# A change to a kernel

A Trainium2 kernel in raw Bass. Each change is traced through the code before it is run; then its result is given, and at the end why.

## The inputs

From the reference program:

~~~python
D_MODEL = 1024
BATCH = 1
SEQ = 512
DEPTH = 2
D_FF = 4 * D_MODEL
NORM_EPS = 1e-6
N_EVEN = (DEPTH + 1) // 2
N_ODD = DEPTH // 2
GDN_HEADS = 8
GDN_HEAD_DIM = 64
GDN_WIDTH = GDN_HEADS * GDN_HEAD_DIM
GDN_CONV = 4
GDN_CHUNK = 64
SC_WIDTH = D_MODEL - GDN_WIDTH
SC_CONV = 3
EVEN_IN = 4 * GDN_WIDTH + 2 * GDN_HEADS + 3 * SC_WIDTH
NSA_HEADS = 16
NSA_HEAD_DIM = D_MODEL // NSA_HEADS
NSA_KV_GROUPS = 4
NSA_HPG = NSA_HEADS // NSA_KV_GROUPS
NSA_KV_WIDTH = NSA_KV_GROUPS * NSA_HEAD_DIM
CMP_BLOCK = 32
CMP_STRIDE = 16
CMP_HIDDEN = 256
SEL_BLOCK = 64
N_SELECT = 16
WINDOW = 512
Q_BLOCK = 128
ODD_IN = NSA_HEADS * NSA_HEAD_DIM + 6 * NSA_KV_WIDTH + 3 * NSA_HEADS
ROPE_THETA = 500000.0
ROPE_DIM = NSA_HEAD_DIM // 4
N_HEADS = D_MODEL // 128
QK_NOPE_DIM = 64
QK_ROPE_DIM = 32
QK_HEAD_DIM = QK_NOPE_DIM + QK_ROPE_DIM
V_HEAD_DIM = 64
ATTN_WIDTH = N_HEADS * V_HEAD_DIM
Q_LORA_RANK = D_MODEL // 4
KV_LORA_RANK = D_MODEL // 4
ROPE_THETA_2 = 10000.0
N_BRANCHES = 2
def setup_inputs(seed=0):
    out = dict(first_inputs(seed))
    for name, value in second_inputs(seed + 1).items():
        if name != "x":
            out[name + "_2"] = value
    return out
def setup_inputs(seed=0):
    import zlib
    import numpy as np
    out = dict(_drawn_inputs(seed))
    spreads = {}
    factors = {'mix_norm': 4.146,
     'mlp_norm': 5.125,
     'final_norm': 5.281,
     'ev_o_norm': 8.0,
     'od_cmp_pos': 3.553,
     'norm_g_2': 4.035,
     'q_latent_g_2': 8.0,
     'kv_latent_g_2': 8.0,
     'w_uq_2': 3.502,
     'q_head_g_2': 8.0,
     'k_head_g_2': 8.0,
     'b_merge_2': 7.545}
    for name, (base, spread) in spreads.items():
        noise = np.random.default_rng([zlib.crc32(name.encode()), seed]).standard_normal(out[name].shape)
        drawn = base * np.exp(spread * noise) if base else spread * noise
        out[name] = jnp.asarray(drawn.astype(out[name].dtype))
    for name, factor in factors.items():
        out[name] = (out[name] * factor).astype(out[name].dtype)
    return out
~~~

## The kernel

This version passes the check below. Parts that the changes do not touch are left out, as marked.

~~~python
import numpy as np
from concourse import mybir
F32 = mybir.dt.float32
F32R = mybir.dt.float32r
BF16 = mybir.dt.bfloat16
ACT = mybir.ActivationFunctionType
ALU = mybir.AluOpType
AX = mybir.AxisListType.X
P = 128
T = 512
D = 1024
KT = D // P
# ... lines 13 to 23 left out
MLA_H, MLA_QK, MLA_NOPE, MLA_ROPE = 8, 96, 64, 32
FG = 4
FK = T // 2 // P
ROPE_SWAP = np.roll(np.arange(MLA_ROPE), MLA_ROPE // 2)
# ... lines 28 to 58 left out
def rope_rows(theta, rot, base, width):
    f4 = np.float32
    half = rot // 2
    inv = (f4(theta) ** (-np.arange(half, dtype=f4) / f4(half))).astype(f4)
    ang = np.arange(T, dtype=f4)[None, :] * inv[:, None]
    cos, sin, part = np.ones((P, T), f4), np.zeros((P, T), f4), np.zeros((P, P), f4)
    for r0 in range(base, P, width):
        for i in range(half):
# ... lines 67 to 71 left out
            part[b, a], part[a, b] = -1.0, 1.0
    return cos, sin, part
def constant_arrays():
    f4 = np.float32
    eye, i, j = np.eye(P, dtype=f4), np.arange(P)[None, :], np.arange(P)[:, None]
    common = np.concatenate([eye, np.ones((P, P), f4)], 1)
    phase0 = np.concatenate([
        (i // 64 == j // 64).astype(f4), (j <= i).astype(f4), np.where(i >= j, f4(0), f4(NEG))], 1)
    cos, sin, rot = rope_rows(500000.0, NSA_ROT, 0, NSA_ROT)
    t = np.arange(T).reshape(NT, P).T[:, :, None]
    c = np.arange(N_CMP)[None, None, :]
    cmp_mask = np.where((c * 16 + 31 <= t) & (c < N_CMP - 1), f4(0), f4(NEG)).reshape(P, -1)
    phase1 = np.concatenate([np.where(i <= j, f4(0), f4(NEG)), cmp_mask, rot, cos, sin], 1)
# ... lines 85 to 88 left out
    phase2 = np.concatenate([np.cos(ang) * norm, -np.sin(ang) * norm, cos, sin, (i // 64 == j // 64).astype(f4),
# ... lines 90 to 92 left out
def stream_of(inp):
    blocks = []
    def pad(w, cols):
        return np.pad(w, ((0, 0), (0, cols - w.shape[1])))
    def add(tiles):
        tiles = list(tiles)
        assert len(tiles) % TILES == 0
        for n in range(0, len(tiles), TILES):
            blocks.append(np.concatenate(tiles[n:n + TILES], 1))
    def out_major(w):
        return [w[k:k + P, m:m + P] for m in range(0, w.shape[1], P) for k in range(0, w.shape[0], P)]
    def in_major(w):
        return [w[k:k + P, m:m + P] for k in range(0, w.shape[0], P) for m in range(0, w.shape[1], P)]
    def mlp(layer):
        up, down = inp["w_up"][layer], inp["w_down"][layer]
        for q in range(FF_PARTS):
            add(out_major(up[:, q * D:(q + 1) * D]))
            add(out_major(down[q * D:(q + 1) * D]))
    w = inp["ev_w_in"][0]
    ab = np.zeros((D, AB_ROWS), w.dtype)
    ab[:, 0:GDN_H], ab[:, 32:32 + GDN_H] = w[:, 2048:2056], w[:, 2056:2064]
    blocks.append(pad(np.concatenate([ab[k:k + P] for k in range(0, D, P)], 1), TILES * P))
    for first in (512, 0, 1024, 1536):
        add(out_major(w[:, first:first + 512]))
    for m in range(4):
        for first in (2064 + 512, 2064 + 1024, 2064):
            add(out_major(w[:, first + m * P:first + (m + 1) * P]))
    w = inp["ev_w_out"][0]
    add(out_major(w[512:]))
    add(out_major(w[:512]))
    mlp(0)
    w = inp["od_w_in"][0]
    order = [d for h in NSA_HEADS for d in range(h * NSA_D, (h + 1) * NSA_D)]
    q_order = [h * NSA_D + d for n, h in enumerate(NSA_HEADS) for d in NSA_ROWS[n % 2]]
    k_order = [g * NSA_D + d for g in range(NSA_G) for d in NSA_ROWS[g % 2]]
    gate = [3 * h + branch for branch in range(3) for h in NSA_HEADS]
    kc, vc, ks, vs, kw, vw = [w[:, 1024 + 256 * n:1280 + 256 * n] for n in range(6)]
    add(out_major(pad(w[:, 2560:2608][:, gate], P)))
    add(out_major(kc))
    add(out_major(vc))
    hidden = [out_major(inp[f"od_cmp_{name}_w1"][0]) for name in ("k", "v")]
    for key, half in NSA_FRONT:
        if key[0] == "cmp1":
            at = 16 * key[2] + 8 * half
            add(hidden[key[1]][at:at + 8])
        else:
            tile = {"q": w[:, q_order], "ks": ks[:, k_order]}[key[0]][:, key[1] * P:key[1] * P + P]
            add(out_major(tile))
    add(out_major(ks[:, k_order][:, P:]))
    add(out_major(kw[:, k_order]))
    add(in_major(np.concatenate([vs, vw], 1)))
    add(out_major(inp["od_w_out"][0][order]))
    mlp(1)
    ang = 2 * np.pi * (np.arange(T)[:, None] * np.arange(T)[None, :] % T) / T
    dft_even, dft_odd = np.cos(ang).astype(np.float32), np.sin(ang).astype(np.float32)
    dft_odd[0] = dft_even[T // 2]
    for l in range(LAYERS2):
        w = inp["w_in_2"][l]
        cq, ckv, kpe, za, uf, zf, ga, gf = np.split(w, np.cumsum([256, 256, 32, 512, 512, 512, 1024]), axis=1)
        kpe = np.concatenate([np.zeros((D, MLA_NOPE), w.dtype), kpe, kpe[:, ROPE_SWAP]], 1)
        for part in (ckv, cq, kpe, uf):
            add(out_major(part))
# ... lines 155 to 162 stand in the diff
        add(b for k in range(FK) for part in (dft_even, dft_odd) for b in in_major(part[k * P:(k + 1) * P]))
        pa, pf = out_major(inp["w_attn_proj_2"][l]), out_major(inp["w_fourier_proj_2"][l])
        for m in range(KT):
            add(out_major(ga[:, m * P:(m + 1) * P]))
            add(out_major(gf[:, m * P:(m + 1) * P]))
            add(pa[4 * m:4 * m + 4] + pf[4 * m:4 * m + 4])
        add(out_major(inp["w_out_2"][l]))
    return np.ascontiguousarray(np.stack(blocks))
def parameter_array(inp):
    out = np.zeros((P, PARAMS_N), np.float32)
    def put(name, a, n=0):
        at = PARAMS[name][0] + n
        out[:a.shape[0], at:at + a.shape[1]] = a
    def tiles(v):
        return v.reshape(-1, P).T
    out[:, PARAMS["eps"][0]] = EPS
    out[:, PARAMS["eps_qk"][0]] = MLA_QK * EPS
    for l in range(2):
        put("mix_norm", tiles(inp["mix_norm"][l]), l * KT)
        put("mlp_norm", tiles(inp["mlp_norm"][l]), l * KT)
    put("final_norm", tiles(inp["final_norm"]))
    put("conv", inp["ev_qkv_conv"][0].reshape(4, 12, P).transpose(2, 1, 0).reshape(P, 48))
    put("sc_conv", inp["ev_sc_conv"][0].reshape(3, 4, P).transpose(2, 1, 0).reshape(P, 12))
    put("o_norm", np.tile(inp["ev_o_norm"][0], 2)[:, None])
    put("a_log", inp["ev_a_log"][0][:, None])
    put("dt_bias", inp["ev_dt_bias"][0][:, None])
    out[0:GDN_H, PARAMS["ab_sign"][0]], out[32:32 + GDN_H, PARAMS["ab_sign"][0]] = 1, -1
    put("cmp_pos", inp["od_cmp_pos"][0].reshape(16, P).T)
    for k in range(2):
        put("cmp_k_w2", inp["od_cmp_k_w2"][0][k * P:(k + 1) * P][:, NSA_ROWS[0] + NSA_ROWS[1]], k * P)
        put("cmp_v_w2", inp["od_cmp_v_w2"][0][k * P:(k + 1) * P], k * NSA_D)
    for l in range(LAYERS2):
        put("norm2", tiles(inp["norm_g_2"][l]), l * KT)
        put("q_latent", tiles(inp["q_latent_g_2"][l]), l * 2)
        put("kv_latent", tiles(inp["kv_latent_g_2"][l]), l * 2)
        gain = inp["q_head_g_2"][l]
        put("q_nope", np.tile(gain[0:MLA_NOPE], 2)[:, None], l)
        put("q_pe", np.tile(gain[MLA_NOPE:], 4)[:, None], l)
        put("q_swap", np.tile(gain[MLA_NOPE + ROPE_SWAP], 4)[:, None], l)
        gain = inp["k_head_g_2"][l]
        put("k_head", np.concatenate([gain, gain[MLA_NOPE + ROPE_SWAP]])[:, None], l)
        put("k_nope", np.tile(inp["k_head_g_2"][l][0:MLA_NOPE], 2)[:, None], l)
# ... lines 205 to 234 left out
    if key[0] in ("kk1", "kk2", "qk"):
        return [(key[0], 2 * key[1] + s) for s in range(2)]
    if key[0] in ("y5", "d5"):
# ... lines 238 to 248 left out
def plan_core():
    block, bank, split, beside, early = {}, {}, {}, {}, set()
    uses, fills, turn, at = [0] * 8, [0] * 8, [0, 0], 0
    def use(key, pool):
        b = pool * GEMM_BANKS + turn[pool] % 4
        turn[pool] += 1
        take(key, b, key in early or pool == 1 and key[0] not in ("lat", "hs2", "kpe"))
    def take(key, b, announced=True):
# ... lines 257 to 262 left out
    def gemm(keys, blocks, pool=0, apart=False):
        nonlocal at
        if apart:
            early.update(keys[:-1])
        for key in keys:
            block[key] = (at, at + blocks - 1)
            use(key, pool)
        at += blocks
# ... lines 271 to 273 left out
        for key in keys:
# ... lines 275 to 279 left out
    def each(name, *rest, n):
        for m in range(n):
            gemm([(name, *rest, m)], 1)
# ... lines 283 to 289 left out
    gemm([("ab",)], 1)
    for t, tile in enumerate(GDN_TILES):
        gemm([tile], 1)
# ... lines 293 to 301 left out
    for m in range(0, KT, 2):
        gemm([("outb", m), ("outb", m + 1)], 1, apart=True)
# ... lines 304 to 313 left out
    for m in range(0, KT, 2):
        gemm([("out", 0, m), ("out", 0, m + 1)], 1, apart=True)
    mlp(0)
    norm(2)
    gemm([("gl_gates",)], 1)
    each("kc", n=2)
    each("vc", n=2)
    splits(*[("kc", kv, i) for kv in range(2) for i in range(2)])
    for key, half in NSA_FRONT:
        if half:
            block[key] = (block[key][0], at)
            at += 1
        else:
            gemm([key], 1)
    scratch("rcol")
    scratch("gateT")
    gemm([("ks", 1)], 1)
    scratch("kcb")
    scratch("vcb")
    each("kw", n=2)
    gemm([("v", tt) for tt in range(NT)], 4)
    for qt in range(NT):
        scratch("sc", qt)
        for i in ROPE_QUERIES.get(qt, ()):
            scratch("rope", i)
    for keys in BESIDE_V:
        for key in keys:
            scratch(*key)
    for j in range(8):
        take(("o1", j), 2 + j % 2, False)
    for n in range(len(NSA_ITEMS)):
        take_pair(("s1", n), (4, 0)[n % 2])
        take_pair(("t1", n), 6)
    each("out", 1, n=KT)
    mlp(1)
    norm("final")
    for l in range(LAYERS2):
        norm(4 + l)
        each("ckv", l, n=2)
        each("cq", l, n=2)
        gemm([("kpe", l, 0)], 1, pool=1)
        each("uf", l, n=4)
        for which in (1, 0):
# ... lines 357 to 364 stand in the diff
            scratch("hs2", l, "k", i)
        scratch("hs2", l, "q")
        each("za", l, n=4)
        each("zf", l, n=4)
        for j in range(4):
            take(("o2", l, j), j % 2, False)
            splits(("oa", l, j))
        for n in range(len(MLA_ITEMS)):
            take_pair(("s2", l, n), (2, 4)[n % 2])
            take_pair(("t2", l, n), 6)
        for k in range(FK):
            for g in range(FG):
                scratch("dd", l, g, k)
        gemm([("f", l, g) for g in range(FG)], FK, apart=True)
        splits(*[("of", l, g) for g in range(FG)])
        for m in range(KT):
            each("ga", l, m, n=1)
            each("gf", l, m, n=1)
            gemm([("ya2", l, m), ("yf2", l, m)], 1, apart=True)
            splits(("m", l, m))
        each("out2", l, n=KT)
    return block, bank, split, beside, early, at
class Core:
    pass
def place(nc, c):
    at = (nc.sbuf_base + 63) // 64 * 64
    top = nc.sbuf_usable_end
    def put(name, shape, offset, dtype=F32):
        size = (4 * int(np.prod(shape[1:])) + 31) // 32 * 32
        assert offset + size <= top, (name, offset + size - top)
        return nc.alloc_sbuf_tensor_at(name, shape, dtype, offset=offset), offset + size
    c.x, at = put("x", [P, KT, T], at)
    c.raw, at = put("raw", [P, RING, TILES * P], at)
    c.w_hi, at = put("w_hi", [P, RING, TILES * P], at, F32R)
    c.w_lo, at = put("w_lo", [P, RING, TILES * P], at, F32R)
    c.stage, at = put("stage", [P, 3, T], at)
    c.common, at = put("common", [P, COMMON_N], at)
    c.params, at = put("params", [P, PARAMS_N], at)
# ... lines 403 to 487 left out
    c.cn_hi, o = put("cn_hi", [P, 4, T], o, F32R)
    c.cn_lo, o = put("cn_lo", [P, 4, T], o, F32R)
# ... lines 490 to 493 left out
    c.q2_r, _ = put("q2_r", [P, MLA_H, T], o, F32R)
    c.q2, o = put("q2", [P, MLA_H, T], o)
# ... lines 496 to 502 left out
    c.q_root, _ = put("q_root", [P, NT, MLA_H], o + 2048)
# ... lines 504 to 606 left out
def program_tensor(pe, nc, c, block, bank, split, beside, early):
# ... lines 608 to 624 left out
    def read(key):
        b, n, _ = bank[key]
        pe.wait_ge(c.bank_read[b], n + 1)
# ... lines 628 to 631 left out
    def gemm(key, x_hi, x_lo, tile0=0, needs=None, cols=T, view=None, beside=None, width=P):
        out = claim(key)[0:width, 0:cols]
        if view:
            out = view(out)
        for k in range(len(x_hi)):
            b, t = block[key][0] + (tile0 + k) // TILES, (tile0 + k) % TILES
            if k == 0 or t == 0:
                pe.wait_ge(c.w_lo_ready, b + 1)
            if needs:
                needs(k)
            w = slice(t * width, t * width + width)
            ins = three(out, c.w_hi[:, b % RING, w], c.w_lo[:, b % RING, w], x_hi[k], x_lo[k],
                        k == 0, k == len(x_hi) - 1)
            if t == TILES - 1:
                ins.then_inc(c.block_used, 1)
            elif key in early and k == len(x_hi) - 1:
                ins.then_inc(fill(key), 1)
            if beside:
                beside(k)
    def token_major(keys, x_hi, x_lo, n_in, needs=None, beside=None):
        outs = [claim(key) for key in keys]
        first, last = block[keys[0]]
        for k in range(n_in):
# ... lines 655 to 657 left out
            if needs:
                needs(k)
# ... lines 660 to 668 left out
    def sum_squares(key, over, n=1, rows=P):
# ... lines 670 to 682 left out
    def parted(*key, first=0):
        return lambda k: pe.wait_ge(c.split_lo, split[(*key, first + k)] + 1)
    h_hi, h_lo = tiles(c.h_hi), tiles(c.h_lo)
    a_hi, a_lo = tiles(c.a_hi), tiles(c.a_lo)
    def mlp(layer):
        n = 2 * layer + 1
        for q in range(FF_PARTS):
            for m in range(KT):
                gemm(("up", layer, q, m), h_hi, h_lo, needs=parted("h", n) if q == m == 0 else None)
                if q == m == 0:
                    norm_sum(n)
            for m in range(KT):
                gemm(("down", layer, q, m), a_hi, a_lo, needs=parted("a", layer, q) if m == 0 else None)
    gemm(("ab",), h_hi, h_lo, needs=parted("h", 0), width=AB_ROWS)
# ... lines 697 to 815 left out
    for t, tile in enumerate(GDN_TILES):
        gemm(tile, h_hi, h_lo, beside=beside_tile(t))
# ... lines 818 to 821 left out
    def short_half(m):
        gemm(("outb", m), a_hi[4:8], a_lo[4:8], tile0=4 * (m % 2), needs=parted("yb") if m == 0 else None)
# ... lines 824 to 873 left out
    for m in range(KT):
        gemm(("out", 0, m), a_hi[0:4], a_lo[0:4], tile0=4 * (m % 2), needs=solved if m == 0 else None)
    mlp(0)
    gemm(("gl_gates",), h_hi, h_lo, needs=parted("h", 2))
    norm_sum(2)
    def block_hidden(key, half):
# ... lines 880 to 882 left out
        if not half:
            parted("kc", kv)(1)
# ... lines 885 to 892 left out
    for name in ("kc", "vc"):
        for i in range(2):
            gemm((name, i), h_hi, h_lo)
    for key, half in NSA_FRONT:
        if key[0] == "cmp1":
            block_hidden(key, half)
        else:
            gemm(key, h_hi, h_lo)
# ... lines 901 to 917 left out
    gemm(("ks", 1), h_hi, h_lo)
# ... lines 919 to 940 left out
    for qt in range(NT):
# ... lines 942 to 944 left out
        if qt < 2:
            gemm(("kw", qt), h_hi, h_lo)
# ... lines 947 to 988 left out
            n = i - 3
            j, qt, brs = NSA_ITEMS[n]
            if n % len(NSA_STEPS) == 0:
                outs[j] = claim(("o1", j))
                for s, o_rows in enumerate(halves_of):
                    r = slice(32 * ((2 * j + s) % 4), 32 * ((2 * j + s) % 4) + 32)
                    mm(outs[j][o_rows, :], c.vcb[r, 2 * (j // 4) + s, :], c.pcT[r, j // 2, :], start=True, stop=False)
            read(("t1", n))
            last = n % len(NSA_STEPS) == NSA_LAST
            for b, br in enumerate(brs):
                for kt in range(qt + 1):
                    for s, o_rows in enumerate(halves_of):
                        v0, at = br * 256 + (2 * (j // 4) + s) * 64, (b * (qt + 1) + kt) * P
                        ins = mm(outs[j][o_rows, qt * P:qt * P + P], c.v[:, kt, v0:v0 + 64], c.probT[:, n % 4, s, at:at + P],
                                 start=False, stop=last and kt == qt)
            if last:
                ins.then_inc(c.attn_out, 1)
    for m in range(KT):
        gemm(("out", 1, m), a_hi, a_lo, needs=(lambda k: read(("o1", k))) if m == 0 else None)
    mlp(1)
    k2 = {n: c.phase2[:, a:a + w] for n, (a, w) in PHASE2.items()}
    for l in range(LAYERS2):
        for name, n in (("ckv", 2), ("cq", 2), ("kpe", 1), ("uf", 4)):
            for i in range(n):
                gemm((name, l, i), h_hi, h_lo, needs=parted("h", 4 + l) if name == "ckv" and i == 0 else None)
                if name == "ckv" and i == 0:
                    norm_sum(5 if l else "final")
                if l == 0 and name == "cq" and i == 1:
                    norm_sum(4)
                if name == "uf" and i == 1:
                    for which in (1, 0):
                        sum_squares(("lat", l, which), ones, 2)
        rope_rows_in = slice(MLA_NOPE, MLA_QK)
        out = claim(("hs2", l, "rope"))
        pe.wait_ge(c.sq_ready, sums[0] + 1)
        mm(out[:, :], ones[rope_rows_in, :], c.sq[rope_rows_in, sums[0] % 2, :], start=True, stop=True).then_inc(c.sq_used, 1)
        sums[0] += 1
        cn_hi, cn_lo = tiles(c.cn_hi, 4), tiles(c.cn_lo, 4)
        for i in range(4):
# ... lines 1028 to 1035 stand in the diff
        def query_sums(first, last):
            if not q_sums:
                q_sums.append(claim(("hs2", l, "q"))[:, 0:NT * MLA_H].rearrange("p (n h) -> p n h", n=NT))
            for i in range(first, last):
                at = sums[0]
                pe.wait_ge(c.sq_ready, at + 1)
                over, h0, n = (k2["blk32_4"], 4 * i, 4) if i < 2 else (k2["blk64_2"][:, 0:P:64], 2 * (i - 2), 2)
                for qt in range(NT):
                    ins = mm(q_sums[0][:, qt, h0:h0 + n], c.sq[:, at % 2, qt * P:qt * P + P], over, start=i == qt == 0, stop=i == 5 and qt == NT - 1,
                             skip_group_check=True)
                ins.then_inc(c.sq_used, 1)
                sums[0] += 1
        b = block[("v2", l, 0)][0]
        pe.wait_ge(c.w_lo_ready, b + 1)
        for tt in range(NT):
            out, t = claim(("v2", l, tt)), slice(tt * P, tt * P + P)
            for k in range(2):
                w = slice(k * T, k * T + T)
                ins = three(out[:, :], c.cn_hi[:, 2 + k, t], c.cn_lo[:, 2 + k, t], c.w_hi[:, b % RING, w], c.w_lo[:, b % RING, w],
                            k == 0, k == 1)
            ins.then_inc(fill(("v2", l, tt)) if tt < NT - 1 else c.block_used, 1)
        query_sums(0, 2)
        def scores(quad):
            jj, qt = quad // NT, quad % NT
            if qt == 0:
                pe.wait_ge(c.heads_ready, 2 * l + jj + 1)
            t, keys = slice(qt * P, qt * P + P), [("s2", l, 2 * quad + i) for i in range(2)]
            outs = []
            for i in range(2):
                outs.append(claim_pair(keys[i]))
                j = 2 * jj + i
                q_hi, q_lo, k_hi, k_lo = c.q_hi[:, j, t], c.q2_r[:, 4 + j, t], c.k_hi[:, j, :], c.k2_r[:, j, :]
                for n, (q, k) in enumerate(((q_lo, k_hi), (q_hi, k_lo), (q_hi, k_hi))):
                    for s in range(2):
                        mm(outs[i][:, s, :], q[pair[s], :], k[pair[s], :], start=n == 0, stop=False)
            q_hi, q_lo, k_hi, k_lo = c.q2_r[:, 2 + jj, t], c.q2_r[:, jj, t], rope_keys_hi(c, l)[jj], c.k2_pe_r[:, jj, :]
            for n, (q, k) in enumerate(((q_lo, k_hi), (q_hi, k_lo), (q_hi, k_hi))):
                for i in range(2):
                    for s in range(2):
# ... lines 1075 to 1106 left out
        for z in range(8):
            gemm((("za", "zf")[z // 4], l, z % 4), h_hi, h_lo, beside=lambda k: first_items(z, k))
# ... lines 1109 to 1133 left out
        for k in range(FK):
            pe.wait_ge(c.w_lo_ready, first + k + 1)
            slot, last = (first + k) % RING, k == FK - 1
            for g in range(FG):
                read(("dd", l, g, k))
                for part in range(2):
                    w, d = slice(part * T, part * T + T), slice(part * P, part * P + P)
                    ins = three(outs[g][:, :], c.d_hi[:, k, g, d], c.d_lo[:, k, g, d], c.w_hi[:, slot, w], c.w_lo[:, slot, w],
                                k == part == 0, last and part == 1)
# ... lines 1143 to 1145 left out
        for m in range(KT):
            gemm(("ga", l, m, 0), h_hi, h_lo)
            gemm(("gf", l, m, 0), h_hi, h_lo)
            gemm(("ya2", l, m), a_hi[0:4], a_lo[0:4], needs=parted("oa", l) if m == 0 else None)
            gemm(("yf2", l, m), a_hi[4:8], a_lo[4:8], tile0=4, needs=parted("of", l) if m == 0 else None)
        m_hi, m_lo = tiles(c.m_hi), tiles(c.m_lo)
        for m in range(KT):
            gemm(("out2", l, m), m_hi, m_lo, needs=parted("m", l) if m == 0 else None)
# ... lines 1154 to 1160 left out
    key = {1: ("out", 0, k), 2: ("down", 0, FF_PARTS - 1, k), 3: ("out", 1, k), "final": ("down", 1, FF_PARTS - 1, k),
           5: ("out2", 0, k)}[n]
# ... lines 1163 to 1173 left out
def source_numbers(split):
    return {key: n for n, key in enumerate(k for k in split if k[0] in ("cn", "m"))}
def program_scalar(act, nc, c, block, bank, split, early, n_blocks):
# ... lines 1177 to 1182 left out
    def weights(upto):
        while count["w"] <= min(upto, n_blocks - 1):
# ... lines 1185 to 1189 left out
            f(c.w_hi[:, b % RING, 0:n], c.raw[:, b % RING, 0:n], ACT.Copy).then_inc(c.w_hi_ready, 1)
            count["w"] += 1
    def product(key):
        weights(block[key][1] + 2)
        if key in early:
            return filled(key)
        act.wait_ge(c.block_used, block[key][1] + 1)
        return c.psum[bank[key][0]]
# ... lines 1198 to 1201 left out
    def read(key):
        b, n, _ = bank[key]
        act.wait_ge(c.bank_read[b], n + 1)
    def release(key):
        return c.bank_read[bank[key][0]]
    def step(ins):
        ins.then_inc(c.scalar_step, 1)
        count["step"] += 1
        act.wait_ge(c.scalar_step, count["step"])
# ... lines 1211 to 1219 left out
    def log_mean(dst, key, width, n=1, rows=P):
# ... lines 1221 to 1225 left out
        for key, out in zip(keys, outs):
            log_mean(out, key, width, n)
        for key, out in zip(keys, outs):
# ... lines 1229 to 1231 left out
    def hi(key, dst, after=None):
        if after:
            read(after)
        elif key in source:
            act.wait_ge(c.split_src, source[key] + 1)
        f(dst, c.stage[:, split[key] % 3, :], ACT.Copy).then_inc(c.split_hi, 1)
# ... lines 1238 to 1246 left out
    def norm_hi(n, k):
        f(c.h_hi[:, k, :], c.x[:, k, :], ACT.Copy, scale=norm_gain(c, pa, n, k)).then_inc(c.split_hi, 1)
# ... lines 1249 to 1315 left out
    def beside_tile(t):
        for k in range(KT):
            for key in BESIDE.get((t, k), ()):
# ... lines 1319 to 1321 left out
                elif key[0] == "vt":
                    f(c.vtok[:, :, :].rearrange("p n d -> p (n d)"), filled(key)[:, :], ACT.Copy).then_inc(release(key), 1)
                elif key[0] == "y5":
                    for a in range(2):
                        odd, part = slice(64 * a + 32, 64 * a + 64), (*key, a)
                        f(c.Y5[odd, :], filled(part)[odd, 0:256], ACT.Copy, scale=-1.0).then_inc(release(part), 1)
                elif key[0] == "d5":
                    part = (*key, 1)
                    f(c.XT[64:96, :, :].rearrange("p s (n e) -> p (s n) e", n=NT)[:, :, 96:128],
                      filled(part)[64:96, 0:256].rearrange("p (n e) -> p n e", n=8), ACT.Copy).then_inc(release(part), 1)
                elif key[0] == "y6":
                    f(c.Y6[64:P, :], filled(key)[64:P, :], ACT.Copy, scale=-1.0).then_inc(release(key), 1)
                elif key[0] == "w":
                    f(c.wT[:, key[1], :], filled(key)[:, :], ACT.Copy).then_inc(release(key), 1)
# ... lines 1336 to 1418 left out
    def step_hi(ch):
        key, cols = ("ya", ch), slice(ch * P, ch * P + P)
        read(("o", ch))
        f(c.a_hi[:, 0:4, cols], c.stage[:, split[key] % 3, :].rearrange("p (a i) -> p a i", a=4), ACT.Copy).then_inc(c.split_hi, 1)
# ... lines 1423 to 1446 left out
    for kv in range(2):
        f(by_phase(c.kc_hi[:, kv, 4, :])[:, :, 0:2], block_positions(pa), ACT.Copy).then_inc(c.kc_hi_ready, 1)
        for i in range(2):
# ... lines 1450 to 1453 left out
            for g in range(2):
                for s in range(2):
                    ins = f(by_phase(c.kc_hi[64 * s:64 * s + 64, kv, 2 * i + g, :])[:, :, 0:N_CMP].rearrange("p h c -> p c h"),
                            tile[64 * g:64 * g + 64, s:T:2].rearrange("p (c h) -> p c h", h=8), ACT.Copy)
# ... lines 1458 to 1461 left out
        key, rows = rope_tiles[i]
# ... lines 1463 to 1469 left out
    for kv in range(2):
        for m in range(2):
            key, i = ("cmp1", kv, m), 2 * kv + m
            out = product(key)
# ... lines 1474 to 1482 left out
    key = ("kcb",)
    act.wait_ge(c.kcb_clear, 1)
    for s in range(2):
        rows = slice(64 * s, 64 * s + 64)
        src = filled(key)[rows, 0:P].rearrange("p (n s c) -> p n s c", s=2, c=N_CMP)[:, :, s]
        ins = f(c.kcb[rows, :, s, :], src, ACT.Copy)
    ins.then_inc(release(key), 1)
    passed("ks", 1)
    f(c.vcb[:, :, :].rearrange("p g d -> p (g d)"), filled(("vcb",))[:, 0:4 * NSA_D], ACT.Copy).then_inc(release(("vcb",)), 1)
# ... lines 1492 to 1494 left out
    def turned(qt):
        key = ("pcT", qt)
        f(c.pcT[:, :, qt * P:(qt + 1) * P], filled(key)[:, :].rearrange("p (i q) -> p i q", i=4), ACT.Copy)\
# ... lines 1498 to 1524 left out
    for tt in (2, 3):
        f(c.v[:, tt, :], c.psum[bank[("v", tt)][0]][:, :], ACT.Copy, scale=c.tiny[:, 20 + tt:21 + tt]).then_inc(release(("v", tt)), 1)
    for i in range(len(NSA_ITEMS) + 3):
        if 2 <= i < len(NSA_ITEMS) + 2:
# ... lines 1529 to 1531 left out
            f(c.probT[:, n % 4, :, 0:end], c.pairs[bank[key][0] // 2][:, :, 0:end], ACT.Copy).then_inc(release(key), 1)
# ... lines 1533 to 1538 left out
                    ins = f(c.prob[:, i % 4, s, e], c.pairs[bank[key][0] // 2][:, s, e], ACT.Exp, bias=c.nb[:, i % 4, m:m + 1],
                            accum_out=c.nb[:, i % 4, 4 + m:5 + m])
            ins.then_inc(release(key), 1)
        if i in (5, 11):
            weights(first + 4 + i // 6)
        if i >= 4 and (i - 4) % len(NSA_STEPS) == NSA_LAST:
            j = (i - 4) // len(NSA_STEPS)
            act.wait_ge(c.attn_out, j + 1)
            f(c.a_hi[:, j, :], c.psum[bank[("o1", j)][0]][:, :], ACT.Copy).then_inc(c.attn_hi, 1)
    act.wait_ge(c.attn_out, 8)
    f(c.a_hi[:, 7, :], c.psum[bank[("o1", 7)][0]][:, :], ACT.Copy).then_inc(c.attn_hi, 1)
    act.dma_start(c.phase2[:, :], c.in_phase2).then_inc(c.phase2_loaded, 16)
    products_before_norm(3, "out", 1)
    act.wait_ge(c.gain_ready, 1)
    mlp(1)
    for l in range(LAYERS2):
        first = block[("ckv", l, 0)][1]
        weights(first + 2)
        if l == 0:
            norm_root("final")
            weights(first + 3)
            for k in range(KT):
                norm_tile(4, k, split_too=False)
            weights(first + 4)
        norm_root(4 + l)
        for i in range(2):
            passed("cq", l, i)
        passed("kpe", l, 0)
        passed("uf", l, 1)
        for i in LATENTS:
            read((("cq", "ckv")[i // 2], l, i % 2))
            square(c.c[:, i, :])
        passed("uf", l, 2)
        rstds([("lat", l, 1), ("lat", l, 0)], 2 * P, 2)
        act.wait_ge(c.kpe_ready, l + 1)
        i, rope_part = count["sq"], slice(MLA_NOPE, MLA_QK)
        f(square_buffer(i, c.sq_used, i + 1)[rope_part, :], c.kpe[rope_part, :], ACT.Square).then_inc(c.sq_ready, 1)
        count["sq"] += 1
        passed("uf", l, 3)
# ... lines 1578 to 1586 stand in the diff
        for i in range(2):
            read(("uq", l, i))
            square(c.q2[:, i, :])
        count["used"] += 5
        for i in range(4):
            act.wait_ge(c.k_sum_ready, l * 4 + i + 1)
            key = ("hs2", l, "k", i)
            f(c.k_root[:, i, :], c.psum[bank[key][0]][:, :], ACT.Ln, bias=eps, scale=1.0 / MLA_QK).then_inc(release(key), 1)
        def value_out(tt):
            key = ("v2", l, tt)
            f(c.v2[:, tt, :], (filled if key in early else product)(key)[:, :], ACT.Copy).then_inc(release(key), 1)
        value_out(0)
        value_out(1)
        passed("v2", l, 0)
        for i in range(4):
            read(("hs2", l, "k", i))
            f(c.k_root[:, i, :], c.k_root[:, i, :], ACT.Exp, scale=-0.5).then_inc(c.k_root_ready, 1)
        value_out(2)
        value_out(3)
        def key_hi(i):
            act.wait_ge(c.heads_full, 6 * l + 3 + i)
            f(c.k_hi[:, i, :], c.k2[:, i, :], ACT.Copy).then_inc(c.heads_hi, 1)
            if i % 2:
                f(rope_keys_hi(c, l)[i // 2], c.k2_pe[:, i // 2, :], ACT.Copy).then_inc(c.heads_hi, 1)
        for i in range(2):
# ... lines 1612 to 1618 stand in the diff
            if i % 2:
                key_hi(i - 5)
                key_hi(i - 4)
        key, q_root = ("hs2", l, "q"), c.q_root[:, :, :].rearrange("p n h -> p (n h)")
        count["used"] += 6
        act.wait_ge(c.sq_used, count["used"])
        f(q_root, c.psum[bank[key][0]][:, 0:NT * MLA_H], ACT.Ln, bias=pa["eps_qk"]).then_inc(release(key), 1)
        read(key)
        f(q_root, q_root, ACT.Exp, scale=-0.5).then_inc(c.q_root_ready, 1)
        read(("za", l, 3))
        f(c.z_a[:, :, :], c.z_a[:, :, :], ACT.Silu).then_inc(c.z_ready, 1)
        for z in range(3):
            passed("zf", l, z)
        base = l * len(MLA_ITEMS)
        def probs(n):
            key = ("s2", l, n)
            j, qt = MLA_ITEMS[n]
            act.wait_ge(c.nb2_ready, base + n + 1)
            for s in range(2):
                ins = f(c.prob2[n % 3][:, s, :], c.pairs[bank[key][0] // 2][:, s, :], ACT.Exp, bias=c.nb2[:, n % 3, s:s + 1],
                        scale=c.q_root[:, qt, 2 * j + s:2 * j + s + 1], accum_out=c.nb2[:, n % 3, 2 + s:3 + s])
            ins.then_inc(release(key), 1)
        def turned_back(n):
            key = ("t2", l, n)
            out = c.pairs[bank[key][0] // 2]
            act.wait_ge(c.half_turned, base + n + 1)
            f(c.probT2[:, n % 2, 0, :], out[:, 0, :], ACT.Copy)
            filled(key)
            f(c.probT2[:, n % 2, 1, :], out[:, 1, :], ACT.Copy).then_inc(release(key), 1)
        def attn_hi(j):
            hi(("oa", l, j), c.a_hi[:, j, :], after=("o2", l, j))
        for q in range(MLA_QUADS + 1):
            if q:
                turned_back(2 * q - 2)
            if q < MLA_QUADS:
                probs(2 * q)
            if q == MLA_QUADS - 1:
                turned_back(2 * q - 1)
# ... lines 1657 to 1666 left out
        for k in range(FK):
            for g in range(FG):
                f(c.d_hi[:, k, g, :], filled(("dd", l, g, k))[:, 0:2 * P], ACT.Copy).then_inc(c.d_hi_ready, 1)
        read(("zf", l, 3))
        f(c.z_f[:, :, :], c.z_f[:, :, :], ACT.Silu).then_inc(c.z_ready, 1)
        for g in range(FG):
            product(("f", l, g))
# ... lines 1674 to 1689 left out
def program_vector(dve, nc, c, block, bank, split, early):
# ... lines 1691 to 1696 left out
    def product(key):
        if key in early:
            return filled(key)
        dve.wait_ge(c.block_used, block[key][1] + 1)
        return c.psum[bank[key][0]]
# ... lines 1702 to 1705 left out
    def read(key):
        b, n, _ = bank[key]
        dve.wait_ge(c.bank_read[b], n + 1)
    def release(key):
        return c.bank_read[bank[key][0]]
    def step(ins):
        ins.then_inc(c.vector_step, 1)
        count["step"] += 1
        dve.wait_ge(c.vector_step, count["step"])
# ... lines 1715 to 1718 left out
    def stage(key, writes=True):
# ... lines 1720 to 1753 left out
    def add_to_x(key, m):
        out = product(key)
        tt_op(c.x[:, m, :], c.x[:, m, :], out[:, :], ALU.add).then_inc(release(key), 1)
    def mlp(layer, next_norm):
        r = root(2 * layer + 1)
        for q in range(FF_PARTS):
            for m in range(KT + 1):
                if m < KT:
                    i, key = (layer * FF_PARTS + q) * KT + m, ("up", layer, q, m)
                    stt(c.relu[:, i % 2, :], product(key)[:, :], 0.0, r, ALU.max, ALU.mult).then_inc(release(key), 1)
# ... lines 1764 to 1780 left out
    key = ("ab",)
    tt_op(x_row, product(key)[ab, :], r[ab, :], ALU.mult).then_inc(release(key), 1)
# ... lines 1783 to 1786 left out
    def causal_taps(n):
        i = QKV_ORDER[n]
        key, u = ("qkv", i), c.sc[:, n % 2, :]
        y = product(key)
# ... lines 1791 to 1807 left out
    def beside_tile(t, steps):
        for k in steps:
            for key in BESIDE.get((t, k), ()):
# ... lines 1811 to 1822 left out
                elif key[0] == "kk1":
                    p = key[1]
                    parts = [("kk1", 2 * p + s) for s in range(2)]
                    for part in parts:
                        filled(part)
# ... lines 1828 to 1833 left out
                    for s, part in enumerate(parts):
                        n = slice(NT * s, NT * s + NT)
                        tt_op(c.Ld[rows, NT * part[1]:NT * part[1] + NT, :], out[rows, n, rows], decay_of_pair(p)[rows, n, rows], ALU.mult)\
                            .then_inc(release(part), 1)
                elif key[0] == "kk2":
# ... lines 1839 to 1842 left out
                    for s in range(2):
                        part = ("kk2", 2 * key[1] + s)
                        tt_op(c.MT[:, s, :], filled(part)[:, :], decay_of(part[1]), ALU.mult).then_inc(release(part), 1)
                elif key[0] == "qk":
                    for s in range(2):
                        part = ("qk", 2 * key[1] + s)
                        tt_op(decay_of(part[1]), filled(part)[:, :], decay_of(part[1]), ALU.mult).then_inc(release(part), 1)
# ... lines 1850 to 1861 left out
                elif key[0] == "d5":
                    part = (*key, 0)
                    out = filled(part)
                    v.tensor_copy(c.X[32:64, :, 0:32], tiles_of(out[32:64, 0:256], 8))
                    v.tensor_copy(c.XT[0:32, :, :].rearrange("p s (n e) -> p (s n) e", n=NT)[:, :, 32:64],
                                  tiles_of(out[0:32, 0:256], 8)).then_inc(release(part), 1)
# ... lines 1868 to 1878 left out
        key, y = ("l2", i), c.qkv[:, i, :]
# ... lines 1880 to 1889 left out
    def gated_conv(i):
        tile = ("hs", i)
        y, gated = product(tile), c.sc[:, 1, :]
# ... lines 1893 to 1900 left out
    for t, tile in enumerate(GDN_TILES):
# ... lines 1902 to 1911 left out
        elif tile[0] == "z":
            tt_op(c.z[:, tile[1], :], product(tile)[:, :], r, ALU.mult).then_inc(release(tile), 1)
        elif tile[0] == "cg":
            if tile[1]:
                lo(("yb", tile[1] - 1), c.a_hi[:, 3 + tile[1], :], c.a_lo[:, 3 + tile[1], :])
            tt_op(c.sc[:, 0, :], product(tile)[:, :], r, ALU.mult).then_inc(release(tile), 1)
        elif tile[0] == "bg":
            key, out = ("yb", tile[1]), product(tile)
# ... lines 1920 to 1943 left out
        o, key = c.psum[bank[("o", ch)][0]], ("ya", ch)
# ... lines 1945 to 1950 left out
        key, cols = ("ya", ch), slice(ch * P, ch * P + P)
# ... lines 1952 to 1992 left out
    key = ("gl_gates",)
    tt_op(c.gate_row[0:48, :], product(key)[0:48, :], r[0:48, :], ALU.mult).then_inc(release(key), 1)
    dve.wait_ge(c.kc_pad, 2)
    for n in range(5):
        if n < 4:
            kv, i = n // 2, n % 2
            bank_key = (("kc", "vc")[kv], i)
            tt_op(stage(("kc", kv, i)), product(bank_key)[:, :], r, ALU.mult).then_inc(release(bank_key), 1)
# ... lines 2001 to 2016 left out
    for key, half in NSA_FRONT:
        if key[0] == "q":
            stt(c.q[:, key[1], :], product(key)[:, :], NSA_D ** -0.5, r, ALU.mult, ALU.mult).then_inc(release(key), 1)
        if half:
            i, n = 2 * key[1] + key[2], 5 * N_CMP
            out, low = product(key), c.rope_t[:, i, 0:n]
# ... lines 2023 to 2028 left out
    def key_tile(name, i):
        dst = {"ks": c.ks, "kw": c.kw}[name]
        tt_op(dst[:, i, :], product((name, i))[:, :], r, ALU.mult).then_inc(release((name, i)), 1)
# ... lines 2032 to 2039 left out
        step(v.reduce_max(top, scores, axis=AX))
# ... lines 2041 to 2046 left out
        step(v.reduce_sum(total, e, axis=AX))
# ... lines 2048 to 2056 left out
        key, b, y = ("rope", i), 2 * (i % 2), c.rope_x[:, i, :]
# ... lines 2058 to 2078 left out
    for tt in range(2):
        v.tensor_scalar(c.v[:, tt, :], product(("v", tt))[:, :], c.tiny[:, 20 + tt:21 + tt], None, ALU.mult)\
# ... lines 2081 to 2118 left out
    for l in range(LAYERS2):
# ... lines 2120 to 2122 left out
        for i in LATENTS:
            key = (("cq", "ckv")[i // 2], l, i % 2)
            tt_op(c.c[:, i, :], product(key)[:, :], r, ALU.mult).then_inc(release(key), 1)
        if l == 0:
            dve.wait_ge(c.phase2_loaded, 16)
        pe_rows, swapped, key, k_gain = slice(MLA_NOPE, MLA_QK), slice(MLA_QK, P), ("kpe", l, 0), pa["k_head"][:, l:l + 1]
        sq0 = squares_before(l)
        tt_op(c.kpe[MLA_NOPE:P, :], product(key)[MLA_NOPE:P, :], r[MLA_NOPE:P, :], ALU.mult).then_inc(release(key), 1)
# ... lines 2131 to 2136 left out
        def group_out(g):
            key = ("uf", l, g)
            tt_op(c.u_f[:, g, :], product(key)[:, :], r, ALU.mult).then_inc(release(key), 1)
        def group_parts(g):
            u = c.u_f[:, g, :]
            read(("uf", l, g))
            v.memset(c.u_odd[g][:, 0:1], 0.0)
            tt_op(c.u_odd[g][:, 1:T // 2], u[:, 1:T // 2], u[:, T - 1:T // 2:-1], ALU.subtract)
            tt_op(u[:, 1:T // 2], u[:, 1:T // 2], u[:, T - 1:T // 2:-1], ALU.add).then_inc(c.u_even_ready, 1)
        group_out(0)
        group_out(1)
        for n in range(5):
            if n < 4:
                i = LATENTS[n]
                if n % 2 == 0:
                    root_c = rstd()
                w = pa[("q_latent", "kv_latent")[i // 2]][:, 2 * l + i % 2:2 * l + i % 2 + 1]
                stt(stage(("cn", l, i)), c.c[:, i, :], w, root_c, ALU.mult, ALU.mult).then_inc(c.split_src, 1)
            if n:
                i = LATENTS[n - 1]
                lo(("cn", l, i), c.cn_hi[:, i, :], c.cn_lo[:, i, :])
        group_out(2)
        group_out(3)
        for i in range(4):
            key = ("kn", l, i)
            v.tensor_copy(c.kn[i], product(key)[:, :]).then_inc(release(key), 1)
        dve.wait_ge(c.sq_used, sq0 + 5)
        rope_sum, key = c.norm[:, 1 - NORMS.index(4 + l) % 2, :], ("hs2", l, "rope")
        v.tensor_copy(rope_sum, c.psum[bank[key][0]][:, :]).then_inc(release(key), 1)
        read(key)
        step(tt_op(c.kpe[pe_rows, :], t0, t1, ALU.add))
        group_parts(0)
        group_parts(1)
        for i in range(4):
            dve.wait_ge(c.sq_used, sq0 + 6 + i)
            out = c.psum[bank[("hs2", l, "k", i)][0]]
            tt_op(out[:, :], out[:, :], rope_sum, ALU.add).then_inc(c.k_sum_ready, 1)
        group_parts(2)
        group_parts(3)
        def gate_tile(z):
            key, dst = ((("za", "zf")[z // 4]), l, z % 4), (c.z_a, c.z_f)[z // 4]
# ... lines 2178 to 2185 stand in the diff
        for i in range(4):
            dve.wait_ge(c.k_root_ready, l * 4 + i + 1)
            for s in range(2):
                r0 = 32 * (2 * (i % 2) + s)
                ins = tt_op(c.k2_pe[r0:r0 + 32, i // 2, :], c.kpe[pe_rows, :], c.k_root[64 * s:64 * s + MLA_ROPE, i, :], ALU.mult)
            stt(c.k2[:, i, :], c.kn[i], nope_gain, c.k_root[:, i, :], ALU.mult, ALU.mult).then_inc(c.heads_full, 1)
            if i == 1:
                gate_tile(0)
        rope_hi = rope_keys_hi(c, l)
        halves = [[(c.q2_r[:, i, :], c.q2[:, i, :], c.q2_r[:, 2 + i, :]) for i in range(2)]]
        for jj in range(2):
            both = (2 * jj, 2 * jj + 1)
            halves.append([(c.q2_r[:, 4 + i, :], c.q2[:, 4 + i, :], c.q_hi[:, i, :]) for i in both])
            halves.append([(c.k2_r[:, i, :], c.k2[:, i, :], c.k_hi[:, i, :]) for i in both]
                          + [(c.k2_pe_r[:, jj, :], c.k2_pe[:, jj, :], rope_hi[jj])])
        n = 12 * l
        for z, tiles_lo in enumerate(halves):
            gate_tile(1 + z)
            for low, full, high in tiles_lo:
                n += 1
                dve.wait_ge(c.heads_hi, n)
                ins = tt_op(low, full, high.bitcast(F32), ALU.subtract)
            if z in (2, 4):
                ins.then_inc(c.heads_ready, 1)
        base = l * len(MLA_ITEMS)
        dve.wait_ge(c.z_ready, 2 * l + 1)
        dve.wait_ge(c.q_root_ready, l + 1)
        def gated_out(j):
            dve.wait_ge(c.attn_out, 8 + 4 * l + j + 1)
            tt_op(stage(("oa", l, j)), c.psum[bank[("o2", l, j)][0]][:, :], c.z_a[:, j, :], ALU.mult)\
                .then_inc(release(("o2", l, j)), 1)
        def low_out(j):
            lo(("oa", l, j), c.a_hi[:, j, :], c.a_lo[:, j, :])
        for q in range(MLA_QUADS + 2):
            if q < MLA_QUADS:
                for n in (2 * q, 2 * q + 1):
                    key, (j, qt), nb = ("s2", l, n), MLA_ITEMS[n], c.nb2[:, n % 3, 0:2]
                    filled(key)
                    step(v.reduce_max(nb, c.pairs[bank[key][0] // 2][:, :, :], axis=AX, negate=True))
# ... lines 2225 to 2248 left out
        for g in range(FG + 1):
            if g < FG:
                key = ("f", l, g)
                tt_op(stage(("of", l, g)), product(key)[:, :], c.z_f[:, g, :], ALU.mult).then_inc(release(key), 1)
            if g:
                lo(("of", l, g - 1), c.a_hi[:, 3 + g, :], c.a_lo[:, 3 + g, :])
        for m in range(KT + 1):
            if m < KT:
                g = [c.sig[:, 2 * (m % 2) + branch, :] for branch in range(2)]
                for branch, name in enumerate(("ga", "gf")):
                    key = (name, l, m, 0)
                    tt_op(g[branch], product(key)[:, :], r, ALU.mult).then_inc(release(key), 1)
                for branch, key in enumerate((("ya2", l, m), ("yf2", l, m))):
                    out = product(key)
# ... lines 2263 to 2278 left out
def build(nc, in_x, in_weights, in_common, in_phase0, in_phase1, in_phase2, in_params, out):
# ... lines 2280 to 2283 left out
    with ctx:
# ... lines 2285 to 2295 left out
        def _(sp):
# ... lines 2297 to 2306 left out
            with sp.Fori(1, n_blocks // RING) as turn:
                for slot in range(RING):
                    sp.wait_ge(c.w_lo_ready, (turn - 1) * RING + slot + 1)
                    sp.dma_start(c.raw[:, slot, :], in_weights[turn * RING + slot]).then_inc(c.raw_loaded[slot], 16)
# ... lines 2311 to 2319 left out
        def _(pool):
# ... lines 2321 to 2326 left out
            with pool.Fori(1, n_blocks // RING) as turn:
                for slot in range(RING):
                    pool.wait_ge(c.w_hi_ready, turn * RING + slot + 1)
# ... lines 2330 to 2357 left out
~~~

## The check

Each version is built for the chip and then run in the instruction-level simulator with its race detector on. The run must end, and the outputs must be finite and agree with the reference within bounds. A version can fail by a data race, a semaphore race, a deadlock, NaN or inf, wrong values, a read of memory that it has not written, or a refusal by the build. The simulator fills memory that was never written with NaN and refuses most reads of bytes that still belong to an earlier tile.

## Change 1, to the kernel above

~~~diff
--- before.py
+++ after.py
@@ -155,8 +155,8 @@
         ukv = inp["w_ukv_2"][l].reshape(256, MLA_H, 2, 64)
         add(out_major(ukv[:, :, 0].reshape(256, 512)))
         uq = inp["w_uq_2"][l].reshape(256, MLA_H, MLA_QK)
-        uq_parts = [uq[:, :, MLA_NOPE:], uq[:, :, MLA_NOPE + ROPE_SWAP], uq[:, :, 0:MLA_NOPE]]
-        add(out_major(np.concatenate([part.reshape(256, -1) for part in uq_parts], 1)))
+        uq = np.concatenate([uq[:, :, MLA_NOPE:].reshape(256, -1), uq[:, :, 0:MLA_NOPE].reshape(256, -1)], 1)
+        add(out_major(np.concatenate([uq[:, 0:4 * P], np.zeros((256, 2 * P), uq.dtype), uq[:, 4 * P:]], 1)))
         add(in_major(ukv[:, :, 1].reshape(256, 512)))
         add(out_major(za))
         add(out_major(zf))
@@ -357,8 +357,9 @@
             scratch("lat", l, which)
         splits(*[("cn", l, i) for i in LATENTS])
         gemm([("kn", l, i) for i in range(4)], 1, apart=True)
-        for i in range(2):
-            gemm([("uq", l, 4 * i + n) for n in range(4)], 1, apart=True)
+        gemm([("uq", l, n) for n in range(4)], 1, apart=True)
+        gemm([("uq", l, n) for n in range(4, 6)], 1, apart=True)
+        turn[0] += 2
         gemm([("v2", l, tt) for tt in range(NT)], 1, apart=True)
         scratch("hs2", l, "rope")
         for i in range(4):
@@ -1028,8 +1029,8 @@
             gemm(("kn", l, i), cn_hi[2:4], cn_lo[2:4], tile0=2 * i, needs=parted("cn", l, first=2) if i == 0 else None)
         if l == 0:
             pe.wait_ge(c.phase2_loaded, 16)
-        for h in range(MLA_H):
-            gemm(("uq", l, h), cn_hi[0:2], cn_lo[0:2], tile0=2 * (h % 4), needs=parted("cn", l) if h == 0 else None)
+        for h in range(6):
+            gemm(("uq", l, h), cn_hi[0:2], cn_lo[0:2], tile0=2 * h if h < 4 else 2 * h - 4, needs=parted("cn", l) if h == 0 else None)
             if 2 <= h < 6:
                 sum_squares(("hs2", l, "k", h - 2), k2["blk64_2"])
         q_sums = []
@@ -1578,9 +1579,9 @@
         for i in LATENTS:
             hi(("cn", l, i), c.cn_hi[:, i, :])
         passed("kn", l, 3)
-        for i in range(MLA_H):
+        for i in range(6):
             key = ("uq", l, i)
-            f(c.q2[:, i, :], product(key)[:, :], ACT.Copy).then_inc(release(key), 1)
+            f(c.q2[:, i if i < 2 else i + 2, :], product(key)[:, :], ACT.Copy).then_inc(release(key), 1)
             if 1 <= i < 5:
                 read(("kn", l, i - 1))
                 square(c.kn[i - 1])
@@ -1612,7 +1613,7 @@
             act.wait_ge(c.heads_full, 6 * l + 1 + i)
             f(c.q2_r[:, 2 + i, :], c.q2[:, i, :], ACT.Copy).then_inc(c.heads_hi, 1)
         for i in range(4, MLA_H):
-            read(("uq", l, i))
+            read(("uq", l, i - 2))
             square(c.q2[:, i, :])
             f(c.q_hi[:, i - 4, :], c.q2[:, i, :], ACT.Copy).then_inc(c.heads_hi, 1)
             passed("za", l, i - 4)
@@ -2178,8 +2179,9 @@
             tt_op(dst[:, z % 4, :], product(key)[:, :], r, ALU.mult).then_inc(release(key), 1)
         for i in range(2):
             dve.wait_ge(c.sq_ready, sq0 + 9 + i + 1)
-            read(("uq", l, 2 + i))
+            read(("uq", l, i))
             y, t = c.q2[:, i, :], c.q2[:, 2 + i, :]
+            step(v.stream_shuffle(t, y, ROPE_SWAP.tolist()))
             stt(t, t, pa["q_swap"][:, l:l + 1], k2["sin4"], ALU.mult, ALU.mult)
             step(stt(y, y, pa["q_pe"][:, l:l + 1], k2["cos4"], ALU.mult, ALU.mult))
             tt_op(y, y, t, ALU.add).then_inc(c.heads_full, 1)
~~~

### Trace

Step 1. The hunks in order.
- stream_of: the swapped rope columns leave the `w_uq_2` stream. Two zero column tiles go in the middle; 16 tiles should remain.
- plan_core: six `uq` keys in groups of 4 and 2, then `turn[0] += 2`.
- program_tensor: six gemms, `tile0` = 2h or 2h-4.
- program_scalar: six copies, to q2 slots 0,1,4,5,6,7; a later `read` uses index i-2.
- program_vector: `read(("uq", l, i))`, then a stepped `stream_shuffle` writes q2 slot 2+i.

Step 2. Do blocks and tiles match? The new `uq` is 256 + 512 = 768 columns: m tiles rope0, rope1, nope0..3. Concatenated: rope0, rope1, nope0, nope1, zero, zero, nope2, nope3. `out_major` puts m outside and k inside, so 16 tiles pass `len(tiles) % TILES == 0` with TILES = 8 (the old eight keys, two k tiles each, filled two blocks). In block 0, h=0..3 use tile0 0,2,4,6. In block 1 the zeros are tiles 0..3; h=4 has tile0 = 4 (nope2) and h=5 has tile0 = 6 (nope3). Each key reads its own weights, and the plan's two gemm calls still advance `at` by 2, so every later block number holds.

Step 3. Are the announcements right? `early.update(keys[:-1])` adds uq 0,1,2 and uq 4. For h=3, k=1 gives t=7, so `block_used` rises once for block 0. For h=4, k=1 gives t=5, and `key in early` increments the fill. For h=5, t=7 raises `block_used` for block 1. `product` mirrors this: `filled` for 0,1,2,4 and `block_used` for 3,5. Each block gets exactly one increment although tiles 0..3 of the second are never multiplied.

Step 4. PSUM banks. Let kn take s..s+3 of pool 0. Then uq0..3 take s..s+3, uq4 and uq5 take s and s+1, and the turn skips s+2 and s+3. v2 0..3 take s..s+3 as before. Could v2 2 overwrite an unread tile? Its bank's previous use is now uq2; use numbers come from the plan's own count, and ScalarE's copy of uq2 releases it. The body of `take` is left out, but a skipped turn adds no use and so no owed `bank_read` increment.

Step 5. Deadlock, run by hand. Squares per layer: four latents (0..3), rope (4), kn (5..8), rope queries (9, 10), nope queries (11..14). PE does uq0, uq1, uq2, then sum k0, which needs square 5. ScalarE issues that at i=1 after uq1's fill. At h=3, sum k1 needs square 6 from i=2, already filled. At i=3, ScalarE needs `block_used` from uq3, issued before sum k1; square 7 reuses the buffer of 5, consumed by k0. At h=4, uq4 claims bank s, released by the uq0 copy; sum k2 takes square 7. At h=5, uq5 claims s+1 from uq1; sum k3 needs square 8, issued at i=4 after uq4's fill, with buffer 6 consumed by k1. At i=5 ScalarE waits for uq5's block, computed before sum k3. Both `2 <= h < 6` and `1 <= i < 5` still run four times inside range(6). No cycle appears.

Step 6. ScalarE's destinations. `i if i < 2 else i + 2` gives 0,1,4,5,6,7. uq2..5 hold nope0..3, which `q_hi[:, i - 4, :]` and the score operands expect in slots 4..7. The later `read(("uq", l, i - 2))` at i=4 names uq2, writer of slot 4; at i=7 it names uq5, writer of slot 7. The producer's completion is thus waited for in each case.

Step 7. Are the values of t right? Each rope tile holds four heads of 32 rows, one head per 32-partition quadrant. ROPE_SWAP is roll by 16: 16..31, 0..15. It is its own inverse, so gather or scatter reading of the mask gives the same rows. The former column `MLA_NOPE + ROPE_SWAP` gave row d the raw value of row swap(d); the shuffle gives that from raw y, before `q_pe` scales it. `q_swap` and `sin4` then apply unchanged.

Step 8. Is the shuffle legal? It is a 32-way permute on VectorE, and the Trainium skill's page on VectorE perf modes lists STREAM_SHUFFLE with fp32 SBUF at 1×. Source and destination are [128, 512] fp32 in SBUF, disjoint slots, both starting at partition 0. The mask is a plain list of 32 integers. The builder's argument order is not printed; `(t, y, mask)` follows the destination-first form of `v.tensor_copy`. Some doubt stays on the signature alone.

Step 9. VectorE ordering. y is written by the uq i copy; `read(("uq", l, i))` waits for that very release. The `sq_ready` wait at sq0+10+i covers ScalarE's square of y before y is rewritten. t is read next on the same engine, and the skill's VectorE page warns that its DRAIN does not make such a read safe. `step(...)` attaches `vector_step` and waits, which covers that read and also the overwrite of y. Then `tt_op(y, y, t)` follows the later step on y's stt, unchanged.

Step 10. Aliases. `q2_r` and `q2` are put at the same offset, so slot 2+i also holds layer 0's rope query high part, read by PE in `scores`. Could layer 1's shuffle overwrite it early? The shuffle waits for the layer 1 uq copy, which needs a layer 1 PE product; the skill's TensorE page states that matmuls start and complete in program order, so all layer 0 scores are finished. Within a layer, ScalarE's write `c.q2_r[:, 2 + i, :]` waits for `heads_full` 6l+1+i, raised after t's last read. Its earlier liveness only shrank, so buffers overlaid in unseen placement lines gain no new overlap.

Step 11. Leftover names: every printed use of `uq` stays in 0..5. Square counts (5, then 6) and `heads_full` and `heads_hi` counts are unchanged; the extra `vector_step` is counted by `step`.

Step 12. Nothing found fails. The riskiest new access is the shuffle's write of aliased slot 2+i, closed by `read(("uq", l, i))` with the `sq_ready` wait before it and `step` after it. The remaining risk is a builder rule on the shuffle that is not visible. The forecast is a pass.

Verdict before the run: it passes the check (chance of passing: 87 in 100).

### Result

The version passed the check. It also gave the right result on a Trainium2 chip.

## Why change 1 passed

A near version deadlocked:

~~~text
DeadlockException: Deadlock detected!
simulate(): machine quiescent with 19 timeline(s) still parked — deadlock:
  Core 0: ACT waits for PE, PE waits for ACT.
  The program has branches, so an instruction said to be still to come may never run.
  Core 0: ACT is stuck at I-2158 (Activation, kernel.py:1583): block_used (Sem132) is 213 and must be >= 214. PE I-13642 (Matmult, kernel.py:631) would add 1, but comes 5 instructions after I-13637, where PE is stuck; 96 more instructions would add to it.
  Core 0: PE is stuck at I-13637 (Matm
~~~

From that version to this one:

~~~diff
--- before.py
+++ after.py
@@ -157,5 +157,5 @@
         uq = inp["w_uq_2"][l].reshape(256, MLA_H, MLA_QK)
         uq = np.concatenate([uq[:, :, MLA_NOPE:].reshape(256, -1), uq[:, :, 0:MLA_NOPE].reshape(256, -1)], 1)
-        add(out_major(pad(uq, 8 * P)))
+        add(out_major(np.concatenate([uq[:, 0:4 * P], np.zeros((256, 2 * P), uq.dtype), uq[:, 4 * P:]], 1)))
         add(in_major(ukv[:, :, 1].reshape(256, 512)))
         add(out_major(za))
@@ -360,4 +360,5 @@
         gemm([("uq", l, n) for n in range(4)], 1, apart=True)
         gemm([("uq", l, n) for n in range(4, 6)], 1, apart=True)
+        turn[0] += 2
         gemm([("v2", l, tt) for tt in range(NT)], 1, apart=True)
         scratch("hs2", l, "rope")
@@ -1030,5 +1031,5 @@
             pe.wait_ge(c.phase2_loaded, 16)
         for h in range(6):
-            gemm(("uq", l, h), cn_hi[0:2], cn_lo[0:2], tile0=2 * (h % 4), needs=parted("cn", l) if h == 0 else None)
+            gemm(("uq", l, h), cn_hi[0:2], cn_lo[0:2], tile0=2 * h if h < 4 else 2 * h - 4, needs=parted("cn", l) if h == 0 else None)
             if 2 <= h < 6:
                 sum_squares(("hs2", l, "k", h - 2), k2["blk64_2"])
~~~

The easiest place to break it is the last tile of the six `uq` products. `uq` 5 is not in `early`, so ScalarE's `product` waits on `block_used`. In `gemm` the PE raises that only under `if t == TILES - 1`. This version has `tile0=2 * h if h < 4 else 2 * h - 4`, so h=5, k=1 gives t = 6 + 1 = 7 and the increment fires. The zero columns in the middle of the stream put nope2 and nope3 at tiles 4 to 7, where that index reads them.

The near version used `pad(uq, 8 * P)` and `2 * (h % 4)`. There h=5 ends at t = 2 + 1 = 3 and increments nothing. The message shows ScalarE at the `uq` copy with `block_used` 213, needing 214. The next increment is likely the last matmul of `v2` 3: its six matmuls fit I-13637 to I-13642.

Without `turn[0] += 2`, `v2` 3 falls in the bank of `uq` 5, which ScalarE has not released. That is likely the claim where PE is stuck; the message is cut before it names the wait. The rule comes from the code: each block owes one `block_used` increment, and for blocks read through `gemm` only the product that reaches tile 7 gives it (the `v2` loop gives its own at the last token tile). The bank skip alone would leave `v2` 1 behind `uq` 5 (not run).

The trace in hindsight. The forecast was right. Step 3 decided it, with step 2: "For h=5, t=7 raises `block_used` for block 1" is the increment the near version lacked. Step 4's bank layout also recounts: with the skip, `v2` 3 follows `uq` 3 rather than `uq` 5. The square counts of step 5 and the destination slots of step 6 agree with the code. Step 4 rested on the left-out body of `take`, and step 8 on an assumed argument order for `stream_shuffle`. The pass and the chip result settle the shuffle's argument order and legality. Step 12 named the shuffle as the riskiest access, while the near failure lay in the tile index closed in step 3.

To carry over. When products are removed from a weight block whose completion is signalled only at its last tile, check that one remaining product still ends on that tile, that the stream puts its weights there, and which products next claim its banks.
